# Transformer forward pass: mixers, latent attention, Hyena convolution, routed experts

A Trainium2 kernel in Tile, and a series of changes to it. Each change is traced through the code, then its result is given.

The kernel carries 256 tokens of width 1024, held in `x` as two blocks of 128, through two mixer layers and then two layers of latent attention with a Hyena branch, the last of which ends in eight experts with two chosen per token. Weights come by DMA into a ring of raw SBUF buffers; `cut` and `split` turn each into a float32r pair, `hi` copied by ScalarE and `lo` subtracted by VectorE or GpSimd. TensorE multiplies such pairs into PSUM banks, and ScalarE and VectorE evacuate them. `weave` advances a main generator and a filler in turn, and `pe_order` keeps TensorE's instructions in code order inside its block. Other order comes mainly from the tracked reads and writes of tiles, the slots of each tag, and the explicit `tc.issue_after` edges.

## The inputs

The reference program's inputs, by name, type and shape:

~~~text
x: float32 [1, 256, 1024]
ffn1_norm: float32 [2, 1024]
ffn1_w_in: float32 [2, 1024, 5632]
ffn1_w_out: float32 [2, 2816, 1024]
mix_norm: float32 [2, 1024]
mix_w_in: float32 [2, 1024, 3072]
conv_w: float32 [2, 31, 256]
conv_b: float32 [2, 256]
conv_ln_g: float32 [2, 256]
conv_ln_b: float32 [2, 256]
ret_norm_g: float32 [2, 256]
mix_w_out: float32 [2, 1024, 1024]
ffn2_norm: float32 [2, 1024]
ffn2_w_in: float32 [2, 1024, 5632]
ffn2_w_out: float32 [2, 2816, 1024]
final_norm: float32 [1024]
c_2: float32 [1, 1024]
ctx_2: float32 [1, 256, 1024]
c_ctx_2: float32 [1024]
w_mod_2: float32 [2, 1024, 6144]
b_mod_2: float32 [2, 6144]
norm1_g_2: float32 [2, 1024]
norm2_g_2: float32 [2, 1024]
w_in_2: float32 [2, 1024, 4256]
q_norm_g_2: float32 [2, 384]
kv_norm_g_2: float32 [2, 256]
w_uq_2: float32 [2, 384, 768]
w_uk_2: float32 [2, 256, 512]
w_uv_2: float32 [2, 256, 512]
hy_short_w_2: float32 [2, 3, 1536]
hy_short_b_2: float32 [2, 1536]
hy_w1_2: float32 [2, 17, 64]
hy_b1_2: float32 [2, 64]
hy_w2_2: float32 [2, 64, 64]
hy_b2_2: float32 [2, 64]
hy_w3_2: float32 [2, 64, 1024]
hy_freq_2: float32 [2, 64]
hy_decay_2: float32 [2, 2, 512]
hy_bias_2: float32 [2, 512]
w_br_attn_2: float32 [2, 512, 1024]
w_br_hy_2: float32 [2, 512, 1024]
w_out_2: float32 [2, 1024, 1024]
ffn_w_gate_2: float32 [1, 1024, 2816]
ffn_w_up_2: float32 [1, 1024, 2816]
ffn_w_down_2: float32 [1, 2816, 1024]
moe_router_2: float32 [1, 1024, 8]
moe_w_gate_2: float32 [1, 8, 1024, 2816]
moe_w_up_2: float32 [1, 8, 1024, 2816]
moe_w_down_2: float32 [1, 8, 2816, 1024]
final_g_2: float32 [1024]
~~~

## The kernel

This version passes the check below. Parts that the changes do not touch are left out, as marked.

~~~python
import math
from itertools import chain
from contextlib import nullcontext
import numpy as np
import concourse.bass as bass
import concourse.tile as tile
from concourse import mybir
from concourse._compat import with_exitstack
F32 = mybir.dt.float32
F32R = mybir.dt.float32r
BF16 = mybir.dt.bfloat16
I32 = mybir.dt.int32
AF = mybir.ActivationFunctionType
ALU = mybir.AluOpType
AX = mybir.AxisListType
PSUM = bass.MemoryType.PSUM
P = 128
D = 1024
KD = D // P
S = 256
NB = S // P
DFF = 2816
EPS = 1e-6
CONV_W = 31
# ... lines 25 to 28 left out
def _consts():
# ... lines 30 to 78 left out
    cl = np.tile(np.arange(64, dtype=f32), 4)
# ... lines 80 to 101 left out
def _layout(inputs):
    return {"vecs": np.ascontiguousarray(np.concatenate([f(inputs[key]) for _, (key, f), _ in _vecs()], axis=1))}
class Feat:
# ... lines 105 to 107 left out
    def span(self, k, n, s):
        c = slice(k % self.per, k % self.per + n)
        hi, lo = self.parts[k // self.per]
        return hi[:, c, s], lo[:, c, s]
    def at(self, k, s):
        hi, lo = self.parts[k // self.per]
        return hi[:, k % self.per, s], lo[:, k % self.per, s]
class Entry:
    def __init__(self, k, x, g, w):
# ... lines 117 to 122 left out
    def rows(self, b):
        k, x = self.k, self.x[:, b]
        r = k.row_rstd(x, D)
        self.ys[b] = [k.scaled(x[:, c], r, self.g[:, c]) for c in (slice(0, 512), slice(512, D))]
    def turn(self, b):
        k = self.k
        trs, k.trs = k.trs, ("tr", ("mm", "acc")[b])
        for h, y in enumerate(self.ys[b]):
            k.split(*self.hT.span(4 * h, 4, slice(b * P, (b + 1) * P)), k.transpose(y))
        k.trs = trs
    def fetch(self):
        n = len(self.wk)
        self.wk += self.k.load_w(self.w[:, n : n + 4])
# ... lines 136 to 142 left out
DOWNS = [(b, k) for b in range(NB) for k in range(6)]
OUT_ORDER = (2, 3, 4, 5, 6, 7, 0, 1)
QUOTAS = [(4, 3, 2, 0, 0, 0), (4, 3, 3, 1, 0, 0), (4, 3, 2, 0, 0, 0), (4, 4, 2, 0, 0, 0)]
class K:
    BUFS = dict(wr=2, wp=4, B=13, b4=4, b2=8, b1=5)
    BANKS = dict(acc=4, mm=2, tr=1, bg=1)
    def __init__(self, ctx, tc, A):
# ... lines 150 to 152 left out
        pool = lambda name, bufs, **kw: ctx.enter_context(tc.tile_pool(name=name, bufs=bufs, **kw))
        self.cp = pool("cp", 1)
        self.sb = pool("sb", 1)
        self.ps = pool("ps", 1, space=PSUM)
        self.dr = pool("dr", 1, space=bass.MemoryType.DRAM)
        self.nw = self.nr = self.nt = self.n = 0
        self.tasks = []
        self.late = 100
        self.pool = 10**6
        self.base = [self.big(tag="wr") for _ in range(self.BUFS["wr"])], [
            self.big(F32R, "wp") for _ in range(self.BUFS["wp"])
        ]
        self.phase(1, 2)
    def phase(self, raws, pairs, trs=("tr",)):
        self.raws = self.base[0] + [self.big() for _ in range(raws)]
        self.pairs = self.base[1] + [self.big(F32R) for _ in range(pairs)]
        self.trs = trs
    def bg(self, n):
        for _ in range(n):
            if self.tasks:
# ... lines 173 to 177 left out
    def bank(self, tag):
        return self.ps.tile([P, 512], F32, tag=tag, name=self.nm(tag), bufs=self.BANKS[tag])
    def acc(self):
        return self.bank("acc")
    def mmb(self):
        return self.bank("mm")
    def trb(self):
        self.nt += 1
        return self.bank(self.trs[self.nt % len(self.trs)])
    def bgb(self):
        return self.bank("bg")
    def tile(self, shape, tag, bufs=None, dt=F32):
        n = 4
        for d in shape[1:]:
            n *= d
        if bufs is None:
            tag, bufs = self.cls(n)
        return self.sb.tile(shape, dt, tag=tag, name=self.nm("t"), bufs=bufs)
# ... lines 196 to 198 left out
    def big(self, dt=F32, tag="B"):
        return self.sb.tile([P, 2048], dt, tag=tag, name=self.nm(tag), bufs=self.BUFS[tag])
    def feat(self, kt, T):
        per = min(kt, 2048 // T)
        parts = []
        for _ in range(0, kt, per):
            if per * T <= 1024:
                t = self.tile([P, 2, per, T], "feat", dt=F32R)
                parts.append((t[:, 0], t[:, 1]))
            else:
                parts.append(tuple(self.tile([P, per, T], "feat", dt=F32R) for _ in range(2)))
        return Feat(parts, per)
    def split(self, hi, lo, src, eng=None):
        self.nc.scalar.activation(hi, src, AF.Copy)
        (eng or self.nc.vector).tensor_tensor(out=lo, in0=src, in1=hi.bitcast(F32), op=ALU.subtract)
    def load_raw(self, src):
        a, b = src.shape[1], src.shape[2]
        self.nr += 1
        raw = self.raws[self.nr % len(self.raws)]
        self.nc.sync.dma_start(out=raw[:, : a * b].rearrange("p (a b) -> p a b", a=a), in_=src)
        return raw, a, b
    def load_w(self, src):
        return self.cut(*self.load_raw(src))
    def cut(self, raw, a, b):
        out = []
        step = max(1, 1024 // b)
        for k0 in range(0, a, step):
            k1 = min(a, k0 + step)
            m = (k1 - k0) * b
            self.nw += 1
            w = self.pairs[self.nw % len(self.pairs)]
            hi, lo = w[:, :m], w[:, 1024 : 1024 + m]
            self.split(hi, lo, raw[:, k0 * b : k0 * b + m], self.nc.gpsimd if self.nw % self.pool == 0 else None)
            out += [(hi[:, i * b : (i + 1) * b], lo[:, i * b : (i + 1) * b]) for i in range(k1 - k0)]
        return out
    def load_wk(self, w, c0, n):
        r = w.rearrange("(k p) n -> p k n", p=P)
        kt = r.shape[1]
        step = -(-kt // -(-kt * n // 2048))
        out = []
        start = self.nw
        for k0 in range(0, kt, step):
            out += self.load_w(r[:, k0 : min(kt, k0 + step), c0 : c0 + n])
        assert self.nw - start <= len(self.pairs)
        return out
    def mm3(self, out, lh, ll, rh, rl, first, last):
# ... lines 245 to 248 left out
    def gemm_tok(self, out, hT, b, wk, c0=0, n=None):
        kt = len(wk)
        s = slice(b * P, (b + 1) * P)
        cs = slice(c0, None if n is None else c0 + n)
        for k in range(kt):
            wh, wl = wk[k]
# ... lines 255 to 272 left out
    def weave(self, main, fill):
        with self.pe_order():
            for n in main:
                for _ in range(n):
                    next(fill, None)
            for _ in fill:
                pass
    def rstd(self, ms, n):
        nc = self.nc
        r = self.tile([P, 1], "rstd", 6)
        nc.vector.tensor_scalar(out=r, in0=ms, scalar1=1.0 / n, scalar2=EPS, op0=ALU.mult, op1=ALU.add)
        self.pow = nc.gpsimd.tensor_tensor(out=r, in0=r, in1=self.mhalf, op=ALU.pow).ins
        return r
    def row_rstd(self, x, n):
        ss = self.tile([P, 1], "ss", 6)
        self.nc.scalar.activation(self.junk[:, :n], x, AF.Square, accum_out=ss)
        return self.rstd(ss, n)
    def row(self, v, bufs=None):
        t = self.tile([P, v.shape[0]], "grow")
        self.nc.gpsimd.dma_start(out=t, in_=v.partition_broadcast(P))
        return t
    def scaled(self, x, r, g):
        y = self.tile([P, x.shape[1]], "y")
        self.nc.vector.scalar_tensor_tensor(out=y, in0=x, scalar=r, in1=g, op0=ALU.mult, op1=ALU.mult)
        return y
    def transpose(self, y):
        n = y.shape[1] // P
        pt = self.trb()[:, : n * P].rearrange("p (k t) -> p k t", k=n)
        for k in range(n):
            self.nc.tensor.transpose(pt[:, k], y[:, k * P : (k + 1) * P], self.ident)
        return pt
    def load_consts(self):
        nc, A = self.nc, self.A
        mats = self.cp.tile([P, 4, P], F32, name="mats")
        nc.scalar.dma_start(out=mats, in_=A["mats"])
        self.ident, self.ntri, self.nones, self.mean256 = (mats[:, i] for i in range(4))
        self.mhalf = self.cp.tile([P, 1], F32, name="mhalf")
        nc.vector.memset(self.mhalf, -0.5)
        self.junk = self.cp.tile([P, D], BF16, name="junk")
        nc.scalar.activation(self.junk[:, :1], self.mhalf, AF.Square)
        self.hycol = self.cp.tile([P, 4], F32, name="hycol")
        nc.scalar.dma_start(out=self.hycol, in_=A["hycol"])
        vecs = self.cp.tile([P, A["vecs"].shape[1]], F32, name="vecs")
# ... lines 316 to 321 left out
    def ffn(self, jobs, nb=NB):
        nc = self.nc
        units = []
        for job in jobs:
            F = job["w"][0].shape[1]
# ... lines 327 to 329 left out
        def gemm(hT, wk, n):
# ... lines 331 to 335 left out
            T = nb * P
# ... lines 337 to 341 left out
        def gate(job, f0, n, last):
# ... lines 343 to 353 left out
            for pg in pgs:
                s = self.tile([P, 512], "silu")[:, : pg.shape[1]]
# ... lines 356 to 358 left out
        def up(job, f0, n, last, parts):
            wk = job.pop("up", None) or self.load_wk(job["w"][1], f0, n)
            out = []
            if f0 == 0 and nb > 1:
                out = [self.tile([P, 2, 512], "gT", dt=F32R) for _ in range(n // S)]
# ... lines 364 to 372 left out
            for s, pu in zip(parts, gemm(job["hT"], wk, n)):
# ... lines 374 to 380 left out
                g = self.tile([P, 2, 512], "gT", dt=F32R)
# ... lines 382 to 439 left out
    def ffn_first(self, x, entry, w_in, w_out, nxt):
        nc = self.nc
        def end(b, dn):
            for h in range(2):
                c = slice(h * 512, (h + 1) * 512)
# ... lines 445 to 453 left out
    def conv_glu(self, hT, w):
        nc = self.nc
        wk = self.load_wk(w, 0, 512)
        W = S + CONV_W - 1
        vp = self.tile([P, 2, W], "vp")
        y, sg = (self.tile([P, 2, S], "cv") for _ in range(2))
        r = self.tile([P, S], "cr")
# ... lines 461 to 504 left out
    def stick_heads(self, g, qT, kT, v, yT):
        nc = self.nc
        zs = []
        for r in range(2):
# ... lines 509 to 517 left out
            for z, n in ((z0, S), (z1, P)):
                a = self.tile([P, 2, n], "sba")
# ... lines 520 to 528 left out
        for z0, z1, sps in zs:
# ... lines 530 to 534 left out
            for z, n in ((z0, S), (z1, P)):
                e = self.tile([P, 2, n], "sbe")
# ... lines 537 to 584 left out
    def retained(self, sc0, sc1, v, gg, ys):
        nc = self.nc
        for b in range(NB):
# ... lines 588 to 594 left out
            st = self.tile([P, 4], "rst", 4)
# ... lines 596 to 598 left out
            sq = self.tile([P, 4, 64], "rsq")
            nc.scalar.activation(sq, y, AF.Square)
            sv = self.tile([P, 4], "rst", 4)
# ... lines 602 to 606 left out
    def mixer(self, x, l, entry, nxt):
# ... lines 608 to 614 left out
        rv, gg = v3(r2, 1536, NB, 256), self.tile([P, NB, 256], "gg")
# ... lines 616 to 618 left out
        v = self.tile([P, NB, 512], "sbv")
# ... lines 620 to 672 left out
        with self.pe_order():
# ... lines 674 to 678 left out
            for i, sc in ((0, 0.125), (1, 1.0)):
                wk = self.load_wk(w, 512 + 512 * i, 512)
                t = self.tile([P, 4, S], f"sbqk{i}")
# ... lines 682 to 720 left out
        def main():
            for n in heads():
                for _ in range(n):
                    some(taps, 1)
                    yield 1
        self.weave(main(), fill())
        return after[0]
    def load_first(self):
        nc, A = self.nc, self.A
        t = self.big()
        v3 = lambda c0, a, n: t[:, c0 : c0 + a * n].rearrange("p (a n) -> p a n", a=a)
        self.decay, self.rot, self.retg = v3(0, 4, S), v3(1024, NB, P), v3(1280, 2, 256)
        with self.tc.high_priority(-self.late):
            nc.gpsimd.dma_start(out=self.rot, in_=A["rot"])
            nc.gpsimd.dma_start(out=self.decay, in_=A["decay"])
            nc.gpsimd.dma_start(out=self.retg, in_=A["ret_norm_g"].partition_broadcast(P))
    def scale_rows(self, x, g):
        nc = self.nc
        gb = self.tile([P, D], "gb")
# ... lines 740 to 747 left out
    def plan_mods(self):
        nc, A = self.nc, self.A
        cs = self.cp.tile([P, 2, KD], F32, name="cs")
        for i, n in enumerate(("c", "c_ctx")):
            nc.scalar.activation(cs[:, i], self.cols[n], AF.Silu)
        self.mod = {}
        ncol = {(0, 0): 48, (0, 1): 48, (1, 0): 48, (1, 1): 16}
        for key, n in ncol.items():
            self.mod[key] = self.cp.tile([P, n], F32, name=f"mod{key[0]}{key[1]}")
        sums = []
        def chunk(l, c0):
            raw = self.ring("wm").rearrange("p (k n) -> p k n", k=KD)
            nc.gpsimd.dma_start(
                out=raw, in_=A["w_mod_2"][l].rearrange("(k p) n -> p k n", p=P)[:, :, c0 : c0 + 256]
            )
            for v in range(2):
                if c0 >= ncol[l, v] * P:
                    continue
                acc = self.ring("wmacc")
                nc.vector.tensor_scalar_mul(acc, raw[:, 0], cs[:, v, 0:1])
                for kk in range(1, KD):
                    nc.vector.scalar_tensor_tensor(
                        out=acc, in0=raw[:, kk], scalar=cs[:, v, kk : kk + 1], in1=acc, op0=ALU.mult, op1=ALU.add
                    )
                sums.append((l, v, c0, acc))
        def collect(keep):
            while len(sums) > keep:
                l, v, c0, acc = sums.pop(0)
                pt = self.bgb()
                q = c0 // P
                for j in range(2):
                    b = slice(j * P, (j + 1) * P)
                    nc.tensor.transpose(pt[:, b], acc[:, b], self.ident)
                for j in range(2):
                    b = slice(j * P, (j + 1) * P)
                    nc.scalar.activation(acc[:, b], pt[:, b], AF.Copy, accum_out=self.mod[l, v][:, q + j : q + j + 1])
                q = slice(q, q + 2)
                m = self.mod[l, v][:, q]
                nc.vector.tensor_tensor(out=m, in0=m, in1=self.cols[f"b_mod{l}"][:, q], op=ALU.add)
        def step(l, c0):
            collect(1)
            chunk(l, c0)
        self.modrows = {k: self.dr.tile([n, P], F32, name=f"modrow{k[0]}{k[1]}") for k, n in ncol.items()}
        def rows(l):
            for v in range(2):
                n = ncol[l, v]
                pt = self.bgb()[:n, :P]
                nc.tensor.transpose(pt, self.mod[l, v], self.ident)
                t = self.ring("wmacc")[:n, :P]
                nc.vector.tensor_copy(t, pt)
                nc.gpsimd.dma_start(out=self.modrows[l, v], in_=t)
        self.plans = [[], []]
        for l in range(2):
            for c0 in range(0, 6 * D, 256):
                self.plans[l].append(lambda l=l, c0=c0: step(l, c0))
            self.plans[l].append(lambda: collect(0))
            self.plans[l].append(lambda l=l: rows(l))
        self.tasks = self.plans[0]
    def modcol(self, l, v, i):
        return self.mod[l, v][:, 8 * i : 8 * i + 8]
    def modrow(self, l, v, i):
        return self.row(self.modrows[l, v].rearrange("k p -> (k p)")[i * D : (i + 1) * D])
    def affine(self, l, v, which, g):
        nc = self.nc
        sh, sc = self.modcol(l, v, 3 * which), self.modcol(l, v, 3 * which + 1)
        a = self.tile([P, KD], "aff", 6)
        nc.vector.scalar_tensor_tensor(out=a, in0=sc, scalar=1.0, in1=g, op0=ALU.add, op1=ALU.mult)
        return a, sh
# ... lines 816 to 831 left out
    def plan_filters(self):
        self.spec = []
        for l in range(2):
            d = self.dr.tile([P, 5, 512], F32, name=f"spec{l}")
# ... lines 836 to 856 left out
    def filter_spec(self, l, dram):
# ... lines 858 to 863 left out
        cv = self.tile([64, 3], "hcv", 2)
# ... lines 865 to 922 left out
    def pe_order(self):
        return self.tc.manual_schedule(engines={mybir.EngineType.PE})
    def norm_affine(self, x, aff, hT, b):
        self.norm_rest(self.norm_rows(x), aff, hT, b)
    def norm_rows(self, x):
        r = self.row_rstd(x, D)
        ys = []
        for h in range(2):
            y = self.tile([P, 512], "y")
# ... lines 932 to 938 left out
    def affine_T(self, pt, aff, k0):
        a, sh = aff
        t = self.tile([P, 4, P], "affT")
        for k in range(4):
            ak, bk = (v[:, k0 + k : k0 + k + 1] for v in (a, sh))
            if k0:
                self.nc.vector.tensor_scalar(out=t[:, k], in0=pt[:, k], scalar1=ak, scalar2=bk, op0=ALU.mult, op1=ALU.add)
            else:
                self.nc.scalar.activation(t[:, k], pt[:, k], AF.Identity, scale=ak, bias=bk)
        return t
# ... lines 949 to 951 left out
    def rope(self, dst, src, b, n):
        nc = self.nc
        tb = self.tile([P, n, 2, 16], "rpt", 2)
# ... lines 955 to 965 left out
    def mla_rows(self, l):
        self.ropet = self.tile([P, NB, 64], "ropet", 1)
        self.nc.gpsimd.dma_start(out=self.ropet, in_=self.A["rope"])
        self.gains = [self.row(self.A[n][l]) for n in ("q_norm_g_2", "kv_norm_g_2")]
    def plan_ctx(self, hT):
        nc = self.nc
        rows = self.A["ctx_2"][0].rearrange("(b p) d -> p b d", p=P)
        def task(b):
            cx = self.tile([P, D], "cx")
            nc.gpsimd.dma_start(out=cx, in_=rows[:, b])
            self.norm_later(cx, 0, 0, 2 + b, hT)()
        self.tasks += [lambda b=b: task(b) for b in range(NB)] + [lambda: self.mla_rows(0)]
    def mla_layer(self, x, l, hT, later):
        nc, A = self.nc, self.A
        full = range(4) if l == 0 else range(2)
        T = P * len(full)
        ns = len(full) // 2
        w = A["w_in_2"][l]
        cq = self.feat(3, T)
        ckv = self.feat(2, 4 * P)
        krope = self.tile([P, 4, 32], "krope", 1)
        gq, gkv = self.gains
        def query(wk, b):
            pq = self.acc()[:, :384]
            self.gemm_tok(pq, hT, b, wk)
            return self.small_norm(pq, 384, gq, cq, b)
        def keys(wk, b):
            pk = self.acc()[:, :288]
            self.gemm_tok(pk, hT, b, wk)
            if b < 2:
                self.rope(krope[:, b : b + 1], pk[:, 256:288].unsqueeze(1), b, 1)
            else:
                nc.scalar.activation(krope[:, b], pk[:, 256:288], AF.Copy)
            return self.small_norm(pk[:, :256], 256, gkv, ckv, b)
        post = []
        for grp in ((2, 3), (0, 1)) if l == 0 else ((0, 1), (2, 3)):
            for f, c0, n in ((query, 0, 384), (keys, 384, 288)):
                if f == query and grp[0] not in full:
                    continue
                wk = self.load_wk(w, c0, n)
                for b in grp:
                    post.append(f(wk, b))
                    if len(post) > 3:
                        post.pop(0)()
                    if later and (l == 1 or f == keys):
                        later.pop(0)()
        while post:
            post.pop(0)()
        qkv = self.attention_in(l, cq, ckv, krope, full, T)
        z, x0 = (self.tile([P, 4, T], "hy") for _ in range(2))
        oT = self.feat(4, T)
        ohT = self.feat(4, T)
        m = self.merge(l, x, hT, oT, ohT, w, full)
        first = self.hyena_in(hT, w, l, T, ns, z, x0)
        def main():
            done = yield from self.attention(l, *qkv, full, oT)
            for _ in first:
                pass
            yield 6
            done()
            yield 3
            yield from self.hyena_out(l, z, x0, ns, T, ohT)
        self.weave(main(), chain(first, next(m)))
        return next(m)
    def attention_in(self, l, cq, ckv, krope, full, T):
        nc, A = self.nc, self.A
        order = (2, 3, 0, 1) if l == 0 else (0, 1, 2, 3)
        kT = [self.tile([96, 4, 4 * P], "kT") for _ in range(2)]
        v = self.tile([P, 4, 512], "v")
        qT = [self.tile([96, 4, T], "qT") for _ in range(2)]
        wk = self.load_wk(A["w_uk_2"][l], 0, 512)
        for b in order:
# ... lines 1038 to 1040 left out
            kt = self.tile([P, 8, 96], "kt")
            nc.scalar.activation(kt[:, :, 0:64], pk.rearrange("p (h d) -> p h d", h=8), AF.Copy)
            nc.vector.tensor_copy(kt[:, :, 64:96], krope[:, b : b + 1].to_broadcast([P, 8, 32]))
            for hh in range(2):
# ... lines 1045 to 1049 left out
        for b in order:
            pv = self.mmb()
            self.gemm_tok(pv, ckv, b, wv)
            nc.scalar.activation(v[:, b], pv, AF.Copy)
        for hh in range(2):
            wq = self.load_wk(A["w_uq_2"][l], hh * 384, 384)
            for b in order:
# ... lines 1057 to 1061 left out
                qt = self.tile([P, 4, 96], "qt")
                q4 = pq.rearrange("p (h d) -> p h d", h=4)
                if b < 2:
                    nc.scalar.activation(qt[:, :, 0:64], q4[:, :, 0:64], AF.Copy)
                    self.rope(qt[:, :, 64:96], q4[:, :, 64:96], b, 4)
                else:
                    nc.scalar.activation(qt, q4, AF.Copy)
                pt = self.trb()[:96].rearrange("p (h t) -> p h t", h=4)
                for h in range(4):
# ... lines 1071 to 1073 left out
    def attention(self, l, qT, kT, v, full, oT):
        nc = self.nc
        scale = 96.0**-0.5
        heads = [(b, hh, h) for b in (2, 3, 0, 1) if b in full for hh in range(2) for h in range(4)]
        blk = {}
        def scores(b, hh, h):
            k0 = 0 if b < 2 else 2
            n = (4 - k0) * P
            if h == 0:
                blk["o"] = self.acc()[:, :256].rearrange("p (h d) -> p h d", h=4), self.tile([P, 4], "sm", 4)
# ... lines 1084 to 1086 left out
            mx = self.tile([P, 1], "mx", 4)
            nc.vector.tensor_reduce(out=mx, in_=ps, op=ALU.max, axis=AX.X)
            nc.vector.tensor_scalar_mul(mx, mx, -scale)
            pr = self.tile([P, 512], "pr")[:, :n]
            nc.scalar.activation(pr, ps, AF.Exp, scale=scale, bias=mx, accum_out=sm[:, h : h + 1])
            return pr, ob, sm
        def turn(b, hh, h, pr):
# ... lines 1094 to 1097 left out
            pT = self.tile([P, 512], "pT")[:, :n]
# ... lines 1099 to 1103 left out
        def mix(b, hh, h, pT, ob, sm):
# ... lines 1105 to 1114 left out
            o = self.tile([P, 4, 64], "o")
            nc.vector.tensor_tensor(out=o, in0=ob, in1=sm.unsqueeze(2).to_broadcast([P, 4, 64]), op=ALU.mult)
            def done():
                pt = self.trb()[:, :256].rearrange("p (c t) -> p c t", c=2)
                of = o.rearrange("p h d -> p (h d)")
                for c in range(2):
                    nc.tensor.transpose(pt[:, c], of[:, c * P : (c + 1) * P], self.ident)
                self.split(*oT.span(2 * hh, 2, slice(b * P, (b + 1) * P)), pt)
# ... lines 1123 to 1164 left out
    def hyena_out(self, l, z, x0, ns, T, ohT):
        nc, A = self.nc, self.A
        if l == 0:
            idft = [self.tile([P, 4, S], "idft", dt=F32R) for _ in range(2)]
            for j in range(2):
                nc.gpsimd.dma_start(out=idft[j], in_=A["idft"][:, j])
        else:
            t = self.tile([P, 2, 4, S], "idft", dt=F32R)
            nc.gpsimd.dma_start(out=t, in_=A["idft"])
            idft = t[:, 0], t[:, 1]
        for s in range(ns):
            tt = slice(s * S, (s + 1) * S)
            yield 4 if s else 0
            zt = self.feat(NB, 512)
            for b in range(NB):
                pt = self.trb().rearrange("p (i t) -> p i t", i=4)
                for i in range(4):
                    nc.tensor.transpose(pt[:, i], z[:, i, s * S + b * P : s * S + (b + 1) * P], self.ident)
                self.split(*zt.at(b, slice(0, 512)), pt.rearrange("p i t -> p (i t)"))
            yield 4
            ys = self.feat(4, 512)
            for f in range(2):
                zf = []
                for r in range(2):
                    pz = self.acc()
                    c = slice((2 * r + f) * P, (2 * r + f + 1) * P)
                    dft = self.tile([P, 2, NB, P], "dfts", dt=F32R)
                    nc.gpsimd.dma_start(out=dft, in_=A["dfts"][:, :, :, c])
                    for b in range(NB):
                        self.mm3(pz, dft[:, 0, b], dft[:, 1, b], *zt.at(b, slice(0, 512)), b == 0, b == NB - 1)
                    zf.append(pz)
                ks = []
                for i in (0, 2, 4) if f == 0 else (1, 3):
                    t = self.tile([P, 512], "spk")
                    nc.sync.dma_start(out=t, in_=self.spec[l][:, i])
                    ks.append(t)
                krr, kri, kii = ks if f == 0 else (ks[0], ks[1], ks[0])
                for r, (ka, kb, op) in enumerate(((krr, kri, ALU.subtract), (kri, kii, ALU.add))):
                    ab = self.tile([P, 2, 512], "cpa")
                    nc.vector.tensor_tensor(out=ab[:, 0], in0=ka, in1=zf[0], op=ALU.mult)
                    nc.vector.tensor_tensor(out=ab[:, 1], in0=kb, in1=zf[1], op=ALU.mult)
                    nc.vector.tensor_tensor(out=ab[:, 0], in0=ab[:, 0], in1=ab[:, 1], op=op)
                    self.split(*ys.at(2 * r + f, slice(0, 512)), ab[:, 0])
                yield (4, 8)[f]
            for i2 in range(2):
                py = self.acc().rearrange("p (i t) -> p i t", i=2)
                for j in range(2):
                    c = slice((2 * i2 + j) * P, (2 * i2 + j + 1) * P)
                    for f in range(4):
                        self.mm3(py[:, j], *ys.at(f, c), idft[0][:, f], idft[1][:, f], f == 0, f == 3)
                for j in range(2):
                    i = 2 * i2 + j
                    t = self.tile([P, S], "hyo")
                    nc.vector.scalar_tensor_tensor(
                        out=t, in0=z[:, i, tt], scalar=self.cols[f"hy_bias{l}"][:, i : i + 1], in1=py[:, j],
                        op0=ALU.mult, op1=ALU.add,
                    )
                    nc.vector.tensor_tensor(out=t, in0=t, in1=x0[:, i, tt], op=ALU.mult)
                    self.split(*ohT.at(i, tt), t)
                yield 2
    def merge(self, l, x, hT, oT, ohT, w, full):
        nc, A = self.nc, self.A
        T = P * len(full)
        order = (2, 3, 0, 1) if l == 0 else (0, 1)
        mT = [self.feat(4, T) for _ in range(2)]
        ms = [None, None]
        def branch(h, i):
# ... lines 1232 to 1234 left out
            if i == 0:
                ms[h] = self.tile([P, len(full), 512], "ms")
            for b in order:
                pg = self.mmb()
                yield from self.tok_steps(pg, hT, b, wg)
                sg[b] = ms[h][:, b] if i == 0 else self.tile([P, 512], "sg")
                nc.scalar.activation(sg[b], pg, AF.Sigmoid)
            wb = self.load_wk(A[br][l], h * 512, 512)
            for b in order:
# ... lines 1244 to 1247 left out
                if i == 1:
                    nc.vector.tensor_tensor(out=t, in0=t, in1=ms[h][:, b], op=ALU.add)
                    pt = self.trb().rearrange("p (k t) -> p k t", k=4)
                    for k in range(4):
                        nc.tensor.transpose(pt[:, k], t[:, k * P : (k + 1) * P], self.ident)
                    self.split(*mT[h].span(0, 4, slice(b * P, (b + 1) * P)), pt)
        yield branch(0, 0)
        for h, i in ((0, 1), (1, 0), (1, 1)):
# ... lines 1256 to 1259 left out
        if l == 0:
            cx = self.tile([P, NB, D], "cxr")
            nc.gpsimd.dma_start(out=cx, in_=A["ctx_2"][0].rearrange("(b p) d -> p b d", p=P))
        def steps(b, h, wo):
            c = slice(h * 512, (h + 1) * 512)
            s = slice(b * P, (b + 1) * P)
            po = self.acc()
            for k in range(KD):
                self.mm3(po, *mT[k // 4].at(k % 4, s), *wo[k], k == 0, k == KD - 1)
                if k == KD // 2 - 1:
                    yield
            t = self.tile([P, 512], "mo")
            nc.vector.tensor_tensor(out=t, in0=gates[b // 2][:, c], in1=po, op=ALU.mult)
            dst = x[:, b, c] if b < 2 else cx[:, b - 2, c]
            nc.vector.tensor_tensor(out=dst, in0=dst, in1=t, op=ALU.add)
            yield
        def out(*a):
            for _ in steps(*a):
                pass
        wo = lambda h: self.load_wk(A["w_out_2"][l], h * 512, 512)
        if l == 0:
            self.phase(0, 4, ("tr", "bg"))
            self.nw = 3
            wos = [wo(h) for h in range(2)]
            res = [x[:, 0], x[:, 1], cx[:, 0], cx[:, 1]]
            joint = self.feat(KD, 4 * P)
            self.trs = ("tr", "bg", "mm", "mm")
            rest = {}
            def rows(b):
                rest[b] = self.norm_later(res[b], 0, 1, b, joint)
# ... lines 1290 to 1305 left out
            yield cx, joint, rest[1]
        else:
            self.phase(0, 4, ("tr", "bg"))
            self.nw = 7
            wos = [wo(h) for h in range(2)]
            yield lambda b, h: steps(b, h, wos[h])
    def ffn_joint(self, x, cx, hT, rest):
        nc, A = self.nc, self.A
# ... lines 1314 to 1316 left out
        for f0 in range(0, DFF, 512):
# ... lines 1318 to 1333 left out
            for j in range(nj):
# ... lines 1335 to 1339 left out
                t = self.tile([P, 512], "silu")
# ... lines 1341 to 1343 left out
            for j in range(nj):
# ... lines 1345 to 1347 left out
                nc.vector.tensor_tensor(out=t, in0=t, in1=pu, op=ALU.mult)
                self.split(*gT.at(j, al), t)
            self.bg(5)
            wdk = self.load_wk(wd[f0 : f0 + n], 0, D)
            def down(b):
                for h in range(2):
# ... lines 1354 to 1358 left out
                    t = self.tile([P, 512], "fo")
                    nc.vector.tensor_tensor(out=t, in0=gates[b // 2][:, c], in1=pd, op=ALU.mult)
                    nc.vector.tensor_tensor(out=res[b][:, c], in0=res[b][:, c], in1=t, op=ALU.add)
            if f0 + n < DFF:
                for b in range(4):
                    down(b)
        self.bg(10000)
        self.trs = ("tr", "mm", "mm")
        self.mla_rows(1)
        hT = self.feat(KD, 4 * P)
# ... lines 1369 to 1376 left out
    def moe(self, x, out, finish):
        nc, A, tc = self.nc, self.A, self.tc
        wgs, wus, wds = A["moe_w_gate_2"][0], A["moe_w_up_2"][0], A["moe_w_down_2"][0]
        self.nr, self.nw = 1, 3
        ahead = self.load_wk(wgs[0], 0, 512)
        up = wus[0].rearrange("(k p) n -> p k n", p=P)[:, :, :512]
        up = [self.load_raw(up[:, k : k + 4]) for k in (0, 4)]
        moec = self.tile([P, 3, P], "moec")
        wr = self.tile([P, KD, 8], "router", 1)
        with tc.issue_after(self.pow):
            nc.gpsimd.dma_start(out=moec, in_=A["moec"])
            nc.gpsimd.dma_start(out=wr, in_=A["moe_router_2"][0].rearrange("(k p) e -> p k e", p=P))
        tails = self.big()
        g2, gout = tails[:, :D], tails[:, D:]
        nc.gpsimd.dma_start(out=g2, in_=self.modrows[1, 0].rearrange("k p -> (k p)")[5 * D :].partition_broadcast(P))
        nc.gpsimd.dma_start(out=gout, in_=A["final_g_2"].partition_broadcast(P))
        a, sh = self.affine(1, 0, 1, self.cols["norm2_g1"])
        xo = self.tile([P, NB, D], "xo")
        one = lambda n, *d: self.tile([P, *d], n, 1)
        w8 = moec[:, 2, 0:8].unsqueeze(1).to_broadcast([P, NB, 8])
        pb = self.acc()[:, :8]
        for k in range(KD):
            nc.tensor.matmul(
                pb, lhsT=sh[:, k : k + 1].to_broadcast([P, P]), rhs=wr[:, k], start=k == 0, stop=k == KD - 1
            )
        lb = one("lb", 8)
        nc.vector.tensor_copy(lb, pb)
        nc.vector.tensor_tensor(out=wr, in0=wr, in1=a.unsqueeze(2).to_broadcast([P, KD, 8]), op=ALU.mult)
        pl = [self.acc()[:, :8] for _ in range(NB)]
        ss = one("ss2", NB, 2)
        def route(b, h):
            c = slice(h * 512, (h + 1) * 512)
            pt = self.transpose(x[:, b, c])
            t = self.tile([P, 4, P], "xT")
            act = nc.scalar.activation(t, pt, AF.Copy)
            yield act
            for k in range(4):
                kk = 4 * h + k
                nc.tensor.matmul(pl[b], lhsT=t[:, k], rhs=wr[:, kk], start=kk == 0, stop=kk == KD - 1)
            yield
        def square(b, h):
            c = slice(h * 512, (h + 1) * 512)
            nc.scalar.activation(self.junk[:, c], x[:, b, c], AF.Square, accum_out=ss[:, b, h : h + 1])
        with self.pe_order():
            outs, routes = {}, {}
            for h in range(2):
                for b in range(NB):
                    outs[b, h], routes[b, h] = finish(b, h), route(b, h)
            every = list(outs)
            for i, q in enumerate(every):
                next(outs[q])
                if i:
# ... lines 1429 to 1439 left out
        lg = one("lg", NB, 8)
        rs = []
        for b in range(NB):
            ms = one("ms1", 1)
            nc.vector.tensor_tensor(out=ms, in0=ss[:, b, 0:1], in1=ss[:, b, 1:2], op=ALU.add)
            rs.append(self.rstd(ms, D))
        for b, r in enumerate(rs):
            nc.vector.scalar_tensor_tensor(out=lg[:, b], in0=pl[b], scalar=r, in1=lb, op0=ALU.mult, op1=ALU.add)
        top, oh, q = one("top", 2, NB), one("oh", 2, NB, 8), one("q", NB, 8)
        m = one("m", NB)
        wide = lambda v: v.unsqueeze(2).to_broadcast([P, NB, 8])
        tt = lambda o, i0, i1, op: nc.vector.tensor_tensor(out=o, in0=i0, in1=i1, op=op)
        for i in range(2):
            nc.vector.tensor_reduce(out=top[:, i], in_=lg, op=ALU.max, axis=AX.X)
            tt(q, lg, wide(top[:, i]), ALU.is_equal)
            tt(q, q, w8, ALU.mult)
            nc.vector.tensor_reduce(out=m, in_=q, op=ALU.max, axis=AX.X)
            tt(oh[:, i], q, wide(m), ALU.is_equal)
            if i == 0:
                nc.vector.scalar_tensor_tensor(
                    out=lg, in0=oh[:, 0], scalar=-3.0e38, in1=lg, op0=ALU.mult, op1=ALU.add
                )
        mask, slot, comb = (one(n, NB, 8) for n in ("mask", "slot", "comb"))
        tt(mask, oh[:, 0], oh[:, 1], ALU.add)
        pr = self.mmb()[:, :16].rearrange("p (b e) -> p b e", b=NB)
        nc.tensor.matmul(pr, lhsT=moec[:, 0], rhs=mask, start=True, stop=False, skip_group_check=True)
        nc.tensor.matmul(pr[:, 1], lhsT=self.nones, rhs=mask[:, 0], start=False, stop=True, skip_group_check=True)
        nc.vector.scalar_tensor_tensor(out=slot, in0=pr, scalar=-1.0, in1=mask, op0=ALU.add, op1=ALU.mult)
        nc.vector.tensor_scalar(out=slot, in0=slot, scalar1=-1.0, scalar2=-1.0, op0=ALU.mult, op1=ALU.add)
        w, most = one("w", 2, NB), one("most", 1)
        ident = self.tile([P, P], "ident", 1, dt=BF16)
        nc.vector.tensor_copy(ident, self.ident)
        count = self.tile([P, 1], "count", 1, dt=I32)
        first = dict(gate=ahead)
        def begin():
            pool, self.pool = self.pool, 1
            first["up"] = [w for r in up for w in self.cut(*r)]
            self.pool = pool
            tt(w[:, 1], top[:, 1], top[:, 0], ALU.subtract)
            nc.scalar.activation(w[:, 1], w[:, 1], AF.Exp)
            nc.vector.tensor_scalar_add(w[:, 0], w[:, 1], 1.0)
            nc.vector.reciprocal(w[:, 0], w[:, 0])
            tt(w[:, 1], w[:, 1], w[:, 0], ALU.mult)
            for i in range(2):
                tt(oh[:, i], oh[:, i], wide(w[:, i]), ALU.mult)
            tt(comb, oh[:, 0], oh[:, 1], ALU.add)
            pc = self.mmb()[:, :8]
            for b in range(NB):
                nc.tensor.matmul(pc, lhsT=self.nones, rhs=mask[:, b], start=b == 0, stop=b == NB - 1)
            nc.vector.tensor_reduce(out=most, in_=pc, op=ALU.min, axis=AX.X)
            nc.vector.tensor_scalar_mul(most, most, -1.0)
            nc.vector.tensor_copy(count, most)
        def gather(e, base, then):
            iota = moec[:, 1]
            if base:
                iota = self.tile([P, P], "iota")
                nc.vector.tensor_scalar_add(iota, moec[:, 1], float(base))
            sr, se = self.tile([P, NB, P], "sr"), self.tile([P, NB, P], "se", dt=BF16)
            for b in range(NB):
                pick = nc.vector.tensor_scalar(
                    out=sr[:, b], in0=iota, scalar1=slot[:, b, e : e + 1], scalar2=rs[b], op0=ALU.is_equal, op1=ALU.mult
                )
            if then:
                with tc.issue_after(pick.ins), tc.issue_after(act.ins), tc.issue_after(self.pow):
                    then()
            for b in range(NB):
                nc.vector.tensor_scalar(
                    out=se[:, b], in0=iota, scalar1=slot[:, b, e : e + 1], scalar2=None, op0=ALU.is_equal
                )
            xe = self.feat(KD, P)
            for h in range(2):
                px = self.trb().rearrange("p (k t) -> p k t", k=4)
                for k in range(4):
                    kk = 4 * h + k
                    for b in range(NB):
                        nc.tensor.matmul(
                            px[:, k], lhsT=x[:, b, kk * P : (kk + 1) * P], rhs=sr[:, b], start=b == 0, stop=b == NB - 1
                        )
                self.split(*xe.span(4 * h, 4, slice(0, P)), self.affine_T(px, (a, sh), 4 * h))
            pt = self.trb().bitcast(BF16)[:, :S]
            for b in range(NB):
                nc.tensor.transpose(pt[:, b * P : (b + 1) * P], se[:, b], ident)
            seT = self.tile([P, S], "seT", dt=F32R)
            nc.vector.tensor_copy(seT, pt)
            return xe, seT
        def scatter(e, dn, seT, old):
            for h in range(2):
                c = slice(h * 512, (h + 1) * 512)
                t = self.tile([P, 512], "ye")
                nc.vector.tensor_tensor(out=t, in0=dn[h], in1=g2[:, c], op=ALU.mult)
                yh = self.tile([P, 2, 512], "yeh", dt=F32R)
                self.split(yh[:, 0], yh[:, 1], t)
                for b in range(NB):
                    po = self.acc()
                    s = slice(b * P, (b + 1) * P)
                    nc.tensor.matmul(po, lhsT=seT[:, s], rhs=yh[:, 0], start=True, stop=False)
                    nc.tensor.matmul(po, lhsT=seT[:, s], rhs=yh[:, 1], start=False, stop=True)
                    nc.vector.scalar_tensor_tensor(
                        out=xo[:, b, c], in0=po, scalar=comb[:, b, e : e + 1], in1=old[:, b, c], op0=ALU.mult, op1=ALU.add
                    )
        def experts(base):
            def job(e, then=None):
                got = {}
                def start():
                    got["xe"], got["seT"] = gather(e, base, then)
                    return got["xe"]
                old = xo if base or e else x
                return dict(
                    w=(wgs[e], wus[e], wds[e]), start=start, end=lambda b, dn: scatter(e, dn, got["seT"], old)
                )
            jobs = [job(e) for e in range(8)]
            if base == 0:
                first.update(job(0, begin))
                jobs[0] = first
            self.ffn(jobs, nb=1)
# ... lines 1555 to 1558 left out
        with tc.If(rv > P):
            experts(P)
        ss = one("ss2", NB, 2)
        for h in range(2):
            c = slice(h * 512, (h + 1) * 512)
            for b in range(NB):
                nc.scalar.activation(self.junk[:, c], xo[:, b, c], AF.Square, accum_out=ss[:, b, h : h + 1])
        for b in range(NB):
            ms = one("ms1", 1)
            nc.vector.tensor_tensor(out=ms, in0=ss[:, b, 0:1], in1=ss[:, b, 1:2], op=ALU.add)
            r = self.rstd(ms, D)
            for h in range(2):
                c = slice(h * 512, (h + 1) * 512)
                nc.vector.scalar_tensor_tensor(
                    out=xo[:, b, c], in0=xo[:, b, c], scalar=r, in1=gout[:, c], op0=ALU.mult, op1=ALU.mult
                )
                nc.sync.dma_start(out=out[:, b, c], in_=xo[:, b, c])
def body(k, outs):
    tc, nc, A = k.tc, k.nc, k.A
    x = k.cp.tile([P, NB, D], F32, name="x")
    rows = lambda a: a.rearrange("(b p) d -> p b d", p=P)
    load = lambda b: nc.sync.dma_start(out=x[:, b], in_=rows(A["x"][0])[:, b])
    ins = {}
    for n in ("ffn1", "ffn2"):
# ... lines 1583 to 1588 left out
    e.turn(0)
    k.nr, k.nw = -1, -1
    e.fetch()
    e.fetch()
    load(1)
    e.rows(1)
    with tc.issue_after(k.pow):
        k.load_first()
        k.plan_mods()
        k.plan_rings(1, True)
        k.plan_filters()
    for l in range(2):
        k.quota = QUOTAS[2 * l]
# ... lines 1602 to 1606 left out
        k.quota = QUOTAS[2 * l + 1]
        e = k.ffn_first(x, e, A["ffn2_w_in"][l], A["ffn2_w_out"][l], None if l else ins["ffn1"][1])
    k.phase(0, 0, ("tr", "bg"))
    k.scale_rows(x, A["final_norm"])
    later = [k.norm_later(x[:, b], 0, 0, b, hT) for b in range(NB)]
    cx, hT, rest = k.mla_layer(x, 0, hT, later)
    k.phase(1, 1)
    k.plan_rings(2, False)
    k.tasks = k.plans[1]
    k.late = 0
    hT, later = k.ffn_joint(x, cx, hT, rest)
    k.phase(0, 0, ("tr", "bg"))
    finish = k.mla_layer(x, 1, hT, later)
    k.phase(5, 4, ("tr", "bg"))
    k.moe(x, rows(outs[0][0]), finish)
@with_exitstack
def program(ctx, tc, A, outs):
    body(K(ctx, tc, A), outs)
_INS = [
    "x", "ffn1_norm", "ffn1_w_in", "ffn1_w_out", "mix_norm", "mix_w_in", "ret_norm_g", "mix_w_out", "ffn2_norm",
# ... lines 1627 to 1631 left out
_OUTS = [((1, S, D), "float32")]
def kernel(**inputs):
# ... lines 1634 to 1640 left out
    for name, a in named.items():
        arrays[f"in_{name}_dram"] = a
        A[name] = nc.dram_tensor(f"in_{name}_dram", a.shape, mybir.dt.from_np(a.dtype), kind="ExternalInput").ap()
    outs = []
    for i, (shape, dtype) in enumerate(_OUTS):
        dt = mybir.dt.from_np(np.dtype(dtype))
        outs.append(nc.dram_tensor(f"out_{i}_dram", shape, dt, kind="ExternalOutput").ap())
    with tile.TileContext(nc, schedule_with_timeline_sim=True) as tc:
# ... lines 1649 to 1652 left out
~~~

## The check

Each version is built for the chip and then run in the instruction-level simulator with its race detector on. The run must end, and the outputs must be finite and agree with the reference within bounds. A version can fail by a data race (a PSUM bank conflict among them), a semaphore race, a deadlock, NaN or inf, wrong values, a read of memory that it has not written, or a refusal by the build. The simulator fills memory that was never written with NaN and refuses most reads of bytes that still belong to an earlier tile. Tile gives a tile its slot at its first write; tiles of one tag take their slots in the order in which the code first writes them, while other ready work may be reordered; a deadlock over slots is found when the kernel is built.

## Change 1, to the kernel above

~~~diff
--- before.py
+++ after.py
@@ -1022,8 +1022,6 @@
             for _ in first:
                 pass
             yield 6
-            done()
-            yield 3
             yield from self.hyena_out(l, z, x0, ns, T, ohT)
         self.weave(main(), chain(first, next(m)))
         return next(m)
@@ -1592,6 +1590,7 @@
     e.fetch()
     load(1)
     e.rows(1)
+    k.pool = 4
     with tc.issue_after(k.pow):
         k.load_first()
         k.plan_mods()
~~~

The change drops the `done()` call and its `yield 3` from `main` in `mla_layer`, and sets `k.pool = 4` so that every fourth weight `split` in `cut` does its subtraction on GpSimd. Two things are to be checked: whether every block of `oT` that `merge` reads is written before that read, and whether the operands GpSimd is given in `split` all lie in SBUF and are ordered with their other users.

`attention` hands a `done` to `main`, and the printed `done` writes one block of its output: `self.split(*oT.span(2 * hh, 2, slice(b * P, (b + 1) * P)), pt)`. The list `heads` ends at b = 1, hh = 1, so the one handed back fills chunks 2 and 3, columns 128 to 255. In layer 0 there are 4 token blocks times 2 values of `hh`, and without the call 7 of the 8 blocks are written. `merge` is given `oT` and walks `order = (2, 3, 0, 1)`, which includes block 1.

In `cut`, `raw` comes from `self.raws` and `w` from `self.pairs`, all made by `big` in the SBUF pool `self.sb`. GpSimd therefore meets no PSUM operand, which the Trainium skill's PSUM page forbids. ScalarE's write of `hi` and the raw DMA are tracked accesses, so the subtraction waits for both. This place holds.

The failure is at `oT` in layer 0: `merge` reads a block whose slot bytes still belong to an earlier tile, and the simulator refuses it. A chip would take stale numbers into tokens 128 to 255.

Verdict: it reads memory that it has not written, or goes out of bounds.

Result: the version read memory that it had not written, or went out of bounds.

~~~text
RuntimeError: Attempt to read data for sbuf tensor t_717_10383 (id: 349) accessed memory that's potentially conflicting with
  - t_610_9674 (line 195, id: 294)
~~~

## Change 2, to the kernel above

~~~diff
--- before.py
+++ after.py
@@ -1391,7 +1391,7 @@
         nc.gpsimd.dma_start(out=g2, in_=self.modrows[1, 0].rearrange("k p -> (k p)")[5 * D :].partition_broadcast(P))
         nc.gpsimd.dma_start(out=gout, in_=A["final_g_2"].partition_broadcast(P))
         a, sh = self.affine(1, 0, 1, self.cols["norm2_g1"])
-        xo = self.tile([P, NB, D], "xo")
+        xo = self.xo = self.tile([P, NB, D], "xo")
         one = lambda n, *d: self.tile([P, *d], n, 1)
         w8 = moec[:, 2, 0:8].unsqueeze(1).to_broadcast([P, NB, 8])
         pb = self.acc()[:, :8]
@@ -1443,6 +1443,9 @@
             ms = one("ms1", 1)
             nc.vector.tensor_tensor(out=ms, in0=ss[:, b, 0:1], in1=ss[:, b, 1:2], op=ALU.add)
             rs.append(self.rstd(ms, D))
+        xh, xl = (self.big(F32R).rearrange("p (b d) -> p b d", b=NB) for _ in range(2))
+        for b, r in enumerate(rs):
+            nc.scalar.activation(xh[:, b], xo[:, b], AF.Copy, scale=r)
         for b, r in enumerate(rs):
             nc.vector.scalar_tensor_tensor(out=lg[:, b], in0=pl[b], scalar=r, in1=lb, op0=ALU.mult, op1=ALU.add)
         top, oh, q = one("top", 2, NB), one("oh", 2, NB, 8), one("q", NB, 8)
@@ -1464,6 +1467,10 @@
         pr = self.mmb()[:, :16].rearrange("p (b e) -> p b e", b=NB)
         nc.tensor.matmul(pr, lhsT=moec[:, 0], rhs=mask, start=True, stop=False, skip_group_check=True)
         nc.tensor.matmul(pr[:, 1], lhsT=self.nones, rhs=mask[:, 0], start=False, stop=True, skip_group_check=True)
+        for b, r in enumerate(rs):
+            nc.vector.scalar_tensor_tensor(
+                out=xl[:, b], in0=xo[:, b], scalar=r, in1=xh[:, b].bitcast(F32), op0=ALU.mult, op1=ALU.subtract
+            )
         nc.vector.scalar_tensor_tensor(out=slot, in0=pr, scalar=-1.0, in1=mask, op0=ALU.add, op1=ALU.mult)
         nc.vector.tensor_scalar(out=slot, in0=slot, scalar1=-1.0, scalar2=-1.0, op0=ALU.mult, op1=ALU.add)
         w, most = one("w", 2, NB), one("most", 1)
@@ -1494,10 +1501,10 @@
             if base:
                 iota = self.tile([P, P], "iota")
                 nc.vector.tensor_scalar_add(iota, moec[:, 1], float(base))
-            sr, se = self.tile([P, NB, P], "sr"), self.tile([P, NB, P], "se", dt=BF16)
+            sr, se = self.tile([P, NB, P], "sr", dt=F32R), self.tile([P, NB, P], "se", dt=BF16)
             for b in range(NB):
                 pick = nc.vector.tensor_scalar(
-                    out=sr[:, b], in0=iota, scalar1=slot[:, b, e : e + 1], scalar2=rs[b], op0=ALU.is_equal, op1=ALU.mult
+                    out=sr[:, b], in0=iota, scalar1=slot[:, b, e : e + 1], scalar2=None, op0=ALU.is_equal
                 )
             if then:
                 with tc.issue_after(pick.ins), tc.issue_after(act.ins), tc.issue_after(self.pow):
@@ -1511,9 +1518,9 @@
                 px = self.trb().rearrange("p (k t) -> p k t", k=4)
                 for k in range(4):
                     kk = 4 * h + k
-                    for b in range(NB):
+                    for i, (xs, b) in enumerate((xs, b) for xs in (xh, xl) for b in range(NB)):
                         nc.tensor.matmul(
-                            px[:, k], lhsT=x[:, b, kk * P : (kk + 1) * P], rhs=sr[:, b], start=b == 0, stop=b == NB - 1
+                            px[:, k], lhsT=xs[:, b, kk * P : (kk + 1) * P], rhs=sr[:, b], start=i == 0, stop=i == 3
                         )
                 self.split(*xe.span(4 * h, 4, slice(0, P)), self.affine_T(px, (a, sh), 4 * h))
             pt = self.trb().bitcast(BF16)[:, :S]
@@ -1522,7 +1529,7 @@
             seT = self.tile([P, S], "seT", dt=F32R)
             nc.vector.tensor_copy(seT, pt)
             return xe, seT
-        def scatter(e, dn, seT, old):
+        def scatter(e, dn, seT):
             for h in range(2):
                 c = slice(h * 512, (h + 1) * 512)
                 t = self.tile([P, 512], "ye")
@@ -1535,7 +1542,7 @@
                     nc.tensor.matmul(po, lhsT=seT[:, s], rhs=yh[:, 0], start=True, stop=False)
                     nc.tensor.matmul(po, lhsT=seT[:, s], rhs=yh[:, 1], start=False, stop=True)
                     nc.vector.scalar_tensor_tensor(
-                        out=xo[:, b, c], in0=po, scalar=comb[:, b, e : e + 1], in1=old[:, b, c], op0=ALU.mult, op1=ALU.add
+                        out=xo[:, b, c], in0=po, scalar=comb[:, b, e : e + 1], in1=xo[:, b, c], op0=ALU.mult, op1=ALU.add
                     )
         def experts(base):
             def job(e, then=None):
@@ -1543,9 +1550,8 @@
                 def start():
                     got["xe"], got["seT"] = gather(e, base, then)
                     return got["xe"]
-                old = xo if base or e else x
                 return dict(
-                    w=(wgs[e], wus[e], wds[e]), start=start, end=lambda b, dn: scatter(e, dn, got["seT"], old)
+                    w=(wgs[e], wus[e], wds[e]), start=start, end=lambda b, dn: scatter(e, dn, got["seT"])
                 )
             jobs = [job(e) for e in range(8)]
             if base == 0:
@@ -1617,7 +1623,7 @@
     hT, later = k.ffn_joint(x, cx, hT, rest)
     k.phase(0, 0, ("tr", "bg"))
     finish = k.mla_layer(x, 1, hT, later)
-    k.phase(5, 4, ("tr", "bg"))
+    k.phase(4, 4, ("tr", "bg"))
     k.moe(x, rows(outs[0][0]), finish)
 @with_exitstack
 def program(ctx, tc, A, outs):
~~~

The change gathers expert rows with float32r matmuls over a scaled pair `xh` and `xl` made from `xo`, makes `scatter` always add into `xo`, and allots one raw buffer fewer. Two things are to be checked: whether the slots of tag `B` suffice for `xh` and `xl` beside the other big tiles, and whether every element of `xo` holds the residual before `xh`, `xl` and `scatter` read it.

`k.phase(4, 4, ("tr", "bg"))` makes 4 raw and 4 pair tiles of tag `B`. `tails` is one more, `xh` and `xl` are two, and `xo` has the same 8192 bytes, which makes 12 of 13 and leaves one for the 8192-byte tile of `xe` in `gather`. The tiles that `merge` still holds, `mT` and the pairs of its second `wo`, end with the matmuls of `finish`; its sums go to `x` and need no new slot of tag `B`. The slots suffice.

In `steps`, layer 1 still writes `dst = x[:, b, c]`, and no printed line uses the new name `self.xo`. `route` and `square` read `x`. In the version it starts from, expert 0's `scatter` filled `xo` from `old`, which was `x` there, over 2 halves and 2 blocks.

Here `nc.scalar.activation(xh[:, b], xo[:, b], AF.Copy, scale=r)` reads `xo` before any instruction has written it, in bytes an earlier tile used, and the simulator refuses that read. Expert 0's `in1=xo[:, b, c]` repeats the fault, but its `po` depends on `xh` and `xl`, so it is met later. A chip would lose the residual.

Verdict: it reads memory that it has not written, or goes out of bounds.

Result: the version read memory that it had not written, or went out of bounds.

~~~text
RuntimeError: Attempt to read data for sbuf tensor t_1620_17538 (id: 838) accessed memory that's potentially conflicting with
  - t_1439_16204 (line 195, id: 737)
~~~

## Change 3, to the kernel above

~~~diff
--- before.py
+++ after.py
@@ -158,7 +158,6 @@
         self.nw = self.nr = self.nt = self.n = 0
         self.tasks = []
         self.late = 100
-        self.pool = 10**6
         self.base = [self.big(tag="wr") for _ in range(self.BUFS["wr"])], [
             self.big(F32R, "wp") for _ in range(self.BUFS["wp"])
         ]
@@ -228,7 +227,7 @@
             self.nw += 1
             w = self.pairs[self.nw % len(self.pairs)]
             hi, lo = w[:, :m], w[:, 1024 : 1024 + m]
-            self.split(hi, lo, raw[:, k0 * b : k0 * b + m], self.nc.gpsimd if self.nw % self.pool == 0 else None)
+            self.split(hi, lo, raw[:, k0 * b : k0 * b + m])
             out += [(hi[:, i * b : (i + 1) * b], lo[:, i * b : (i + 1) * b]) for i in range(k1 - k0)]
         return out
     def load_wk(self, w, c0, n):
@@ -1022,8 +1021,6 @@
             for _ in first:
                 pass
             yield 6
-            done()
-            yield 3
             yield from self.hyena_out(l, z, x0, ns, T, ohT)
         self.weave(main(), chain(first, next(m)))
         return next(m)
@@ -1472,9 +1469,7 @@
         count = self.tile([P, 1], "count", 1, dt=I32)
         first = dict(gate=ahead)
         def begin():
-            pool, self.pool = self.pool, 1
             first["up"] = [w for r in up for w in self.cut(*r)]
-            self.pool = pool
             tt(w[:, 1], top[:, 1], top[:, 0], ALU.subtract)
             nc.scalar.activation(w[:, 1], w[:, 1], AF.Exp)
             nc.vector.tensor_scalar_add(w[:, 0], w[:, 1], 1.0)
~~~

The change removes `self.pool`, so every weight `split` in `cut` subtracts on the Vector engine, and drops `done()` with its `yield 3` from `main` in `mla_layer`. Two things are to be checked: whether the `up` splits in `begin` can run on Vector under the `tc.issue_after` edges without a circular wait, and whether every block of `oT` that `merge` reads has been written.

`begin` runs as `then()` inside `tc.issue_after(pick.ins)`, `tc.issue_after(act.ins)` and `tc.issue_after(self.pow)`. Its two raw buffers give four cuts of 1024 columns; each copy to `hi` goes to ScalarE and each subtraction now to VectorE behind `pick`. `pick` needs `iota`, `slot` and `rs`, none of which depends on the `up` weights. The raw DMAs and the earlier readers of the pair tiles also stand earlier in the code. Every edge points backward, so no circle forms.

`done` in `attention` writes chunks `2 * hh` and `2 * hh + 1` of `oT` for one token block, and `heads` ends at b = 1, hh = 1. `main` receives that closure from `yield from self.attention(...)` and now never calls it. In layer 0 that leaves 7 of 8 blocks written, with chunks 2 and 3 at columns 128 to 255 missing in both `hi` and `lo`.

`merge` gets `oT` and its `order = (2, 3, 0, 1)` covers block 1. It reads slot bytes that still belong to an earlier tile, which the simulator refuses; on a chip those tokens would be wrong.

Verdict: it reads memory that it has not written, or goes out of bounds.

Result: the version read memory that it had not written, or went out of bounds.

~~~text
RuntimeError: Attempt to read data for sbuf tensor t_717_10383 (id: 349) accessed memory that's potentially conflicting with
  - t_610_9674 (line 194, id: 294)
~~~

## Change 4, to the kernel above

~~~diff
--- before.py
+++ after.py
@@ -158,7 +158,6 @@
         self.nw = self.nr = self.nt = self.n = 0
         self.tasks = []
         self.late = 100
-        self.pool = 10**6
         self.base = [self.big(tag="wr") for _ in range(self.BUFS["wr"])], [
             self.big(F32R, "wp") for _ in range(self.BUFS["wp"])
         ]
@@ -228,7 +227,7 @@
             self.nw += 1
             w = self.pairs[self.nw % len(self.pairs)]
             hi, lo = w[:, :m], w[:, 1024 : 1024 + m]
-            self.split(hi, lo, raw[:, k0 * b : k0 * b + m], self.nc.gpsimd if self.nw % self.pool == 0 else None)
+            self.split(hi, lo, raw[:, k0 * b : k0 * b + m])
             out += [(hi[:, i * b : (i + 1) * b], lo[:, i * b : (i + 1) * b]) for i in range(k1 - k0)]
         return out
     def load_wk(self, w, c0, n):
@@ -1472,9 +1471,7 @@
         count = self.tile([P, 1], "count", 1, dt=I32)
         first = dict(gate=ahead)
         def begin():
-            pool, self.pool = self.pool, 1
             first["up"] = [w for r in up for w in self.cut(*r)]
-            self.pool = pool
             tt(w[:, 1], top[:, 1], top[:, 0], ALU.subtract)
             nc.scalar.activation(w[:, 1], w[:, 1], AF.Exp)
             nc.vector.tensor_scalar_add(w[:, 0], w[:, 1], 1.0)
~~~

The change removes `self.pool` and the GpSimd choice in `cut`, so every weight `split`, including the `up` weights cut in `begin`, subtracts on the Vector engine. Two things are to be checked: whether no remaining code depends on `self.pool`, and whether the `up` splits placed on Vector behind `pick.ins` in `begin` can finish without waiting on work queued behind them.

`self.pool` stands on four printed lines: the assignment in `__init__`, the test `self.nw % self.pool == 0` in `cut`, and the save and restore in `begin`. The diff removes all four, and the `pool` lambda in `__init__` is a separate local name. `split` keeps `eng=None`, so `(eng or self.nc.vector)` picks VectorE for the cut numbered 0 after `k.nr, k.nw = -1, -1` as well as for the `up` cuts. The formula stays `src` minus `hi` in fp32, and no new tile is made.

In `begin`, two raw buffers of 4 by 512 give four cuts, so four subtractions join VectorE behind `pick.ins`. Each needs its raw DMA, which stands before the routing in the code, and ScalarE's copy to `hi`, which follows `act.ins`. `pick` reads `iota`, `slot` and `rs`, and none of these uses the `up` weights. Earlier readers of the pair tiles precede them in the code too.

Both inputs start at partition 0, so the hazard of differing quadrants on the Trainium skill's VectorE page does not arise. Every wait points to earlier work, and both places hold.

Verdict: it passes the check.

Result: the version passed the check.

## Change 5, to the kernel above

~~~diff
--- before.py
+++ after.py
@@ -1391,7 +1391,7 @@
         nc.gpsimd.dma_start(out=g2, in_=self.modrows[1, 0].rearrange("k p -> (k p)")[5 * D :].partition_broadcast(P))
         nc.gpsimd.dma_start(out=gout, in_=A["final_g_2"].partition_broadcast(P))
         a, sh = self.affine(1, 0, 1, self.cols["norm2_g1"])
-        xo = self.tile([P, NB, D], "xo")
+        xo = x
         one = lambda n, *d: self.tile([P, *d], n, 1)
         w8 = moec[:, 2, 0:8].unsqueeze(1).to_broadcast([P, NB, 8])
         pb = self.acc()[:, :8]
@@ -1443,6 +1443,9 @@
             ms = one("ms1", 1)
             nc.vector.tensor_tensor(out=ms, in0=ss[:, b, 0:1], in1=ss[:, b, 1:2], op=ALU.add)
             rs.append(self.rstd(ms, D))
+        xh, xl = (self.big(F32R).rearrange("p (b d) -> p b d", b=NB) for _ in range(2))
+        for b, r in enumerate(rs):
+            nc.scalar.activation(xh[:, b], xo[:, b], AF.Copy, scale=r)
         for b, r in enumerate(rs):
             nc.vector.scalar_tensor_tensor(out=lg[:, b], in0=pl[b], scalar=r, in1=lb, op0=ALU.mult, op1=ALU.add)
         top, oh, q = one("top", 2, NB), one("oh", 2, NB, 8), one("q", NB, 8)
@@ -1464,6 +1467,10 @@
         pr = self.mmb()[:, :16].rearrange("p (b e) -> p b e", b=NB)
         nc.tensor.matmul(pr, lhsT=moec[:, 0], rhs=mask, start=True, stop=False, skip_group_check=True)
         nc.tensor.matmul(pr[:, 1], lhsT=self.nones, rhs=mask[:, 0], start=False, stop=True, skip_group_check=True)
+        for b, r in enumerate(rs):
+            nc.vector.scalar_tensor_tensor(
+                out=xl[:, b], in0=xo[:, b], scalar=r, in1=xh[:, b].bitcast(F32), op0=ALU.mult, op1=ALU.subtract
+            )
         nc.vector.scalar_tensor_tensor(out=slot, in0=pr, scalar=-1.0, in1=mask, op0=ALU.add, op1=ALU.mult)
         nc.vector.tensor_scalar(out=slot, in0=slot, scalar1=-1.0, scalar2=-1.0, op0=ALU.mult, op1=ALU.add)
         w, most = one("w", 2, NB), one("most", 1)
@@ -1522,7 +1529,7 @@
             seT = self.tile([P, S], "seT", dt=F32R)
             nc.vector.tensor_copy(seT, pt)
             return xe, seT
-        def scatter(e, dn, seT, old):
+        def scatter(e, dn, seT):
             for h in range(2):
                 c = slice(h * 512, (h + 1) * 512)
                 t = self.tile([P, 512], "ye")
@@ -1535,7 +1542,7 @@
                     nc.tensor.matmul(po, lhsT=seT[:, s], rhs=yh[:, 0], start=True, stop=False)
                     nc.tensor.matmul(po, lhsT=seT[:, s], rhs=yh[:, 1], start=False, stop=True)
                     nc.vector.scalar_tensor_tensor(
-                        out=xo[:, b, c], in0=po, scalar=comb[:, b, e : e + 1], in1=old[:, b, c], op0=ALU.mult, op1=ALU.add
+                        out=xo[:, b, c], in0=po, scalar=comb[:, b, e : e + 1], in1=xo[:, b, c], op0=ALU.mult, op1=ALU.add
                     )
         def experts(base):
             def job(e, then=None):
@@ -1543,9 +1550,8 @@
                 def start():
                     got["xe"], got["seT"] = gather(e, base, then)
                     return got["xe"]
-                old = xo if base or e else x
                 return dict(
-                    w=(wgs[e], wus[e], wds[e]), start=start, end=lambda b, dn: scatter(e, dn, got["seT"], old)
+                    w=(wgs[e], wus[e], wds[e]), start=start, end=lambda b, dn: scatter(e, dn, got["seT"])
                 )
             jobs = [job(e) for e in range(8)]
             if base == 0:
@@ -1617,7 +1623,7 @@
     hT, later = k.ffn_joint(x, cx, hT, rest)
     k.phase(0, 0, ("tr", "bg"))
     finish = k.mla_layer(x, 1, hT, later)
-    k.phase(5, 4, ("tr", "bg"))
+    k.phase(4, 4, ("tr", "bg"))
     k.moe(x, rows(outs[0][0]), finish)
 @with_exitstack
 def program(ctx, tc, A, outs):
~~~

The change makes `xo` another name for `x`, so `scatter` accumulates into `x`, computes a scaled pair `xh` and `xl`, leaves the matmuls in `gather` as they were, and allots one raw buffer fewer. Two things are to be checked: whether the slots of tag `B` suffice for `xh` and `xl`, and whether `x` holds the residual without expert contributions whenever `gather` reads it.

`k.phase(4, 4, ("tr", "bg"))` makes 8 tiles of tag `B`; `tails`, `xh` and `xl` bring the count to 11 of 13. `xo` is now `x`, which lives in the pool `cp` and takes no slot here, so two remain for the `xe` tiles of `gather`. The new pair has no reader in `gather`. The slots suffice.

`scatter` writes `xo[:, b, c]` with `in1=xo[:, b, c]`, which means `x` grows by `comb` times the expert's output. `gather` still multiplies `lhsT=x[:, b, kk * P : (kk + 1) * P]` by `sr`, which carries `rs[b]`, fixed before the experts. `mask` adds two one-hot choices, so every token goes to two experts, and the jobs run from e = 0 to e = 7.

Take a token chosen by experts 0 and 7. Expert 0's `scatter` has added its output to the token's row before expert 7's `gather` reads it, and the tracked write-then-read makes that read see the sum. Expert 7 is then fed the residual plus another expert's output, scaled by the old `rs`. No access races, and the output values are wrong.

Verdict: it gives wrong values.

Result: the version gave wrong values.

~~~text
output 0 (1, 256, 1024): relative error 2.042e-02 (under 2e-2 is asked for); farthest at (0, 255, 309): -2.315100908279419 for -0.9433140158653259
~~~
